# A change to a kernel

A Trainium2 kernel in Tile for eight cores. Each change is traced through the code before it is run; then its result is given, and at the end why.

## The inputs

From the reference program:

~~~python
D_MODEL = 1024
BATCH = 1
SEQ = 256
DEPTH = 1
RET_HEADS = 4
RET_DV = D_MODEL // RET_HEADS
RET_DK = RET_DV // 2
RET_CHUNK = 128
SC_WIDTH = D_MODEL
CONV_WIDTH = 3
NSA_DH = 64
NSA_HEADS = D_MODEL // NSA_DH
NSA_KV_HEADS = 4
NSA_HPG = NSA_HEADS // NSA_KV_HEADS
CMP_BLOCK = 32
CMP_STRIDE = 16
CMP_HIDDEN = 256
SLC_BLOCK = 64
N_SELECT = 16
WINDOW = 512
Q_CHUNK = 64
D_FF = ((8 * D_MODEL // 3 + 127) // 128) * 128
N_BRANCH = 3
EPS = 1e-6
NEG = -1e30
FORCE = 1e6
RET_QK_W = RET_HEADS * RET_DK
RET_V_W = RET_HEADS * RET_DV
NSA_Q_W = NSA_HEADS * NSA_DH
NSA_KV_W = NSA_KV_HEADS * NSA_DH
IN_SPLITS = (RET_QK_W, RET_QK_W, RET_V_W, RET_V_W, SC_WIDTH, SC_WIDTH, SC_WIDTH,
             NSA_Q_W, 6 * NSA_KV_W, 3 * NSA_HEADS, N_BRANCH * D_MODEL)
IN_WIDTH = sum(IN_SPLITS)
IN_OFFSETS = tuple(np.cumsum(IN_SPLITS)[:-1].tolist())
kernel_name = 'hybrid_retention_shortconv_nsa_block'
_drawn_inputs = setup_float32
def setup_float32(seed: int = 0) -> dict:
    key = jax.random.key(0)
    ks = jax.random.split(key, 17)
    nrm = jax.random.normal
    f32 = jnp.float32
    return {
        'x': nrm(ks[0], (BATCH, SEQ, D_MODEL), f32),
        'attn_norm_w': 1.0 + 0.02 * nrm(ks[1], (DEPTH, D_MODEL), f32),
        'w_in': nrm(ks[2], (DEPTH, D_MODEL, IN_WIDTH), f32) * D_MODEL ** -0.5,
        'ret_norm_w': 1.0 + 0.02 * nrm(ks[3], (DEPTH, RET_V_W), f32),
        'w_ret_out': nrm(ks[4], (DEPTH, RET_V_W, D_MODEL), f32) * RET_V_W ** -0.5,
        'sc_conv_w': nrm(ks[5], (DEPTH, CONV_WIDTH, SC_WIDTH), f32) * CONV_WIDTH ** -0.5,
        'w_sc_out': nrm(ks[6], (DEPTH, SC_WIDTH, D_MODEL), f32) * SC_WIDTH ** -0.5,
        'nsa_cmp_pos': 0.02 * nrm(ks[7], (DEPTH, 2, CMP_BLOCK, NSA_DH), f32),
        'nsa_cmp_w1': nrm(ks[8], (DEPTH, 2, CMP_BLOCK * NSA_DH, CMP_HIDDEN), f32) * (CMP_BLOCK * NSA_DH) ** -0.5,
        'nsa_cmp_w2': nrm(ks[9], (DEPTH, 2, CMP_HIDDEN, NSA_DH), f32) * CMP_HIDDEN ** -0.5,
        'w_nsa_out': nrm(ks[10], (DEPTH, NSA_Q_W, D_MODEL), f32) * NSA_Q_W ** -0.5,
        'w_mix_out': nrm(ks[11], (DEPTH, D_MODEL, D_MODEL), f32) * D_MODEL ** -0.5,
        'ffn_norm_w': 1.0 + 0.02 * nrm(ks[12], (DEPTH, D_MODEL), f32),
        'w_ffn_up': nrm(ks[13], (DEPTH, D_MODEL, 2 * D_FF), f32) * D_MODEL ** -0.5,
        'ffn_conv_w': nrm(ks[14], (DEPTH, CONV_WIDTH, 2 * D_FF), f32) * CONV_WIDTH ** -0.5,
        'w_ffn_down': nrm(ks[15], (DEPTH, D_FF, D_MODEL), f32) * D_FF ** -0.5,
        'final_norm_w': 1.0 + 0.02 * nrm(ks[16], (D_MODEL,), f32),
    }
def setup_float32(seed=0):
    import zlib
    import numpy as np
    out = dict(_drawn_inputs(seed))
    spreads = {}
    factors = {'ret_norm_w': 8.0, 'nsa_cmp_pos': 39.574, 'ffn_norm_w': 4.457, 'final_norm_w': 8.161}
    for name, (base, spread) in spreads.items():
        noise = np.random.default_rng([zlib.crc32(name.encode()), seed]).standard_normal(out[name].shape)
        drawn = base * np.exp(spread * noise) if base else spread * noise
        out[name] = __import__('jax').numpy.asarray(drawn.astype(out[name].dtype))
    for name, factor in factors.items():
        out[name] = (out[name] * factor).astype(out[name].dtype)
    return out
def setup_inputs():
    return {k: jnp.asarray(v).astype(jnp.bfloat16) for k, v in setup_float32(0).items()}
~~~

## The kernel

This version passes the check below.

~~~python
import ml_dtypes
import numpy as np
import concourse.bass as bass
from concourse import mybir
from concourse.replica_groups import get_cc_xor_peer_info
BF = mybir.dt.bfloat16
F = mybir.dt.float32
OP = mybir.AluOpType
AF = mybir.ActivationFunctionType
AX = mybir.AxisListType
ET = mybir.EngineType
C8 = ("core_a", "core_b", "hbm")
NEG = -1e30
EPS = 1e-6
def input_shard_spec():
    return {
        "w_ret_out": (None, None, C8),
        "w_sc_out": (None, None, C8),
        "w_nsa_out": (None, None, C8),
        "w_mix_out": (None, None, C8),
        "w_ffn_down": (None, None, C8),
        "sc_conv_w": (None, None, C8),
        "ret_norm_w": (None, C8),
        "ffn_norm_w": (None, C8),
        "final_norm_w": (C8,),
    }
def _tables():
    p = np.arange(128)
    t = np.arange(256, dtype=np.float64)
    theta = 10000.0 ** (-np.linspace(0.0, 1.0, 64))
    ang = theta[:, None] * t[None, :]
    cos = np.concatenate([np.cos(ang)] * 2, 0)
    sin = np.concatenate([np.sin(ang)] * 2, 0)
    perm = np.zeros((128, 128))
    for m in range(64):
        perm[m + 64, m] = -1.0
        perm[m, m + 64] = 1.0
    n = np.arange(16)
    cmask = np.zeros((128, 2, 16))
    any1 = np.zeros((128, 2))
    for tt in range(2):
        tok = tt * 128 + p
        cmask[:, tt, :] = np.where(16 * n[None, :] + 31 <= tok[:, None], 0.0, NEG)
        any1[:, tt] = tok >= 31
    cm = np.repeat(cmask[:, :, None, :], 2, 2)
    cols = [cos, sin, perm, cm.reshape(128, 64), any1]
    tab = np.concatenate(cols, 1)
    off, o = [], 0
    for c in cols:
        off.append(o)
        o += c.shape[1]
    lg = np.log1p(-(2.0 ** (-5.0 - np.arange(4, dtype=np.float64))))
    dt = np.zeros((4, 128, 384))
    q = np.arange(256)
    for h in range(4):
        rel0 = q[None, :] - p[:, None]
        d0 = np.where(rel0 >= 0, np.exp(lg[h] * np.maximum(rel0, 0)), 0.0)
        dt[h, :, 0:256] = d0
        dt[h, :, 256:384] = d0[:, 0:128]
    dt *= 128.0 ** -0.5
    return tab.astype(ml_dtypes.bfloat16), off, dt.astype(ml_dtypes.bfloat16)
MS = [(0, 128), (128, 128), (256, 96)]
WINDOW = 3.0
MANUAL = {ET.PE, ET.SP, ET.Pool, ET.DVE, ET.Activation}
def kernel(tc, ins, outs):
    nc = tc.nc
    tab_np, off, dt_np = _tables()
    tab_d = nc.inline_tensor(tab_np, name="tab")
    dt_d = nc.inline_tensor(dt_np, name="dtab")
    with (
        tc.sbuf_pool(name="sb", bufs=1) as sb,
        tc.psum_pool(name="pz", bufs=3) as pz_pool,
        tc.psum_pool(name="pq", bufs=5) as pq_pool,
    ):
        with tc.manual_schedule(engines=MANUAL):
            _body(tc, nc, ins, outs, tab_np.shape[1], off, tab_d, dt_d, sb, pz_pool, pq_pool)
def _body(tc, nc, ins, outs, tabw, off, tab_d, dt_d, sb, pz_pool, pq_pool):
    V, A, G, T, S = nc.vector, nc.scalar, nc.gpsimd, nc.tensor, nc.sync
    def st(shape, dt, name):
        return sb.tile(shape, dt, name=name)
    def psz(shape, dt=F):
        return pz_pool.tile(shape, dt, name="pz", tag="pz")
    def psq(shape, dt=F):
        return pq_pool.tile(shape, dt, name="pq", tag="pq")
    yall = [st([128, 8, 256], BF, f"yall{b}") for b in range(3)]
    mall = st([128, 2, 8, 128], BF, "mall")
    xall = st([128, 2, 8, 128], BF, "xall")
    ssall = st([128, 8, 2], F, "ssall")
    gall = [st([128, 8, 256], BF, "gall0"), st([128, 8, 256], BF, "gall1"), st([128, 2, 6, 128], BF, "gall2")]
    fall = st([128, 2, 8, 128], BF, "fall")
    fssall = st([128, 8, 2], F, "fssall")
    kvx = st([128, 2, 256], BF, "kvx")
    rqx = st([128, 2, 256], BF, "rqx")
    bsx = st([128, 2, 12], F, "bsx")
    scr = st([128, 256], BF, "scr")
    sbx = st([128, 2, 256], BF, "sbx")
    sgx = st([128, 2, 256], BF, "sgx")
    cxx = st([64, 2, 80], BF, "cxx")
    blkall = st([128, 8, 30], BF, "blkall")
    hall = st([128, 8, 2, 15], BF, "hall")
    shared = yall + [mall, xall, ssall] + gall + [fall, fssall, kvx, rqx, bsx, scr, sbx, sgx, cxx, blkall, hall]
    x = ins["x"][0]
    xt = st([128, 2, 1024], BF, "xt")
    S.dma_start(out=xt[:, 0, :], in_=x[0:128, :])
    A.dma_start(out=xt[:, 1, :], in_=x[128:256, :])
    stA = st([8, 128], BF, "stA")
    A.dma_start(out=stA[:], in_=ins["attn_norm_w"][0].rearrange("(k p) -> k p", p=128))
    r = S.partition_id()
    g = r // 2
    half = r % 2
    vpid = V.partition_id()
    vhalf = vpid % 2
    def slot(t, h):
        return t[:, bass.ds(h, 1), :].rearrange("p a b -> p (a b)")
    win = ins["w_in"][0].rearrange("(k p) n -> p k n", p=128)
    hist = []
    SYNC = mybir.DependencyInfo(mybir.DependencyClass.Sync, mybir.DependencyReason.DATA)
    def load(out, in_, cost, after=None):
        i = S.dma_start(out=out, in_=in_)
        tot = 0.0
        for nm, c in reversed(hist):
            tot += c
            if tot > WINDOW:
                tc.add_manual_dep(i.ins, nm, SYNC)
                break
        if after is not None:
            tc.add_manual_dep(i.ins, after.ins.name, SYNC)
        hist.append((i.ins.name, cost))
    def wload(name, pieces):
        w = st([128, 8, sum(n for _, n in pieces)], BF, name)
        c = 0
        for o, n in pieces:
            ks = (0, 8) if n < 128 else (0, 4, 8)
            for k0, k1 in zip(ks, ks[1:]):
                load(w[:, k0:k1, c:c + n], win[:, k0:k1, bass.ds(o, n)], {6: 0.4, 64: 0.73, 128: 0.73, 256: 0.78}[n])
            c += n
        return w
    wkv = wload("wkv", [(7168 + (2 + j) * 256 + half * 512 + g * 64, 64) for j in range(2)])
    wkc = wload("wkc", [(7168 + half * 256 + g * 64, 64), (8704 + r * 6, 6)])
    wq = wload("wq", [(6144 + r * 128, 128)])
    stP = st([32, 64], BF, "stP")
    load(stP[:], ins["nsa_cmp_pos"][0][bass.ds(half, 1)].rearrange("c l d -> l (c d)"), 0.1)
    wr = wload("wr", [(half * 512 + g * 128, 128)])
    tab = st([128, tabw], BF, "tab_s")
    load(tab[:], tab_d[:], 0.6)
    w1 = st([128, 4, 256], BF, "w1")
    w1v = ins["nsa_cmp_w1"][0].rearrange("c (q j p) h -> p q c j h", p=128, q=8)
    for c in range(2):
        load(w1[:, 2 * c:2 * c + 2, :], w1v[:, bass.ds(r, 1), c].rearrange("p q j h -> p (q j) h"), 0.4)
    wrv = wload("wrv", [(1024 + r * 128, 128)])
    wsb = wload("wsb", [(3072 + g * 256 - half * 1024, 256)])
    stQ = st([5, 128], BF, "stQ")
    load(stQ[0:1, :], ins["ret_norm_w"][:, :], 0.1)
    load(stQ[1:4, :], ins["sc_conv_w"][0], 0.1)
    load(stQ[4:5, :], ins["ffn_norm_w"][:, :], 0.1)
    dT = st([128, 384], BF, "dT")
    load(dT[:], dt_d[:][bass.ds(g, 1)].rearrange("a p n -> p (a n)"), 0.3)
    wsc = wload("wsc", [(4096 + half * 1024 + g * 256, 256)])
    w2 = st([128, 2, 64], BF, "w2")
    load(w2[:], ins["nsa_cmp_w2"][0][bass.ds(half, 1)].rearrange("c (h p) d -> p (c h) d", p=128), 0.2)
    wout = {}
    def oload(nme, after=None):
        w = st([128, 8, 128], BF, nme + "_s")
        load(w[:], ins[nme][0].rearrange("(p k) n -> p k n", k=8), 0.78, after=after)
        wout[nme] = w
    wmg = wload("wmg", [(8752 + half * 1024 + g * 256, 256)])
    wmg2 = wload("wmg2", [(8752 + 2048 + r * 128, 128)])
    stB = st([6, 352], BF, "stB")
    for av in range(2):
        load(stB[av * 3:av * 3 + 3, :], ins["ffn_conv_w"][0][:, bass.ds(av * 2816 + r * 352, 352)], 0.1)
    oload("w_sc_out")
    fnr = st([1, 128], BF, "fnr")
    load(fnr[:], ins["final_norm_w"][:].rearrange("(q f) -> q f", q=1), 0.1)
    wmix = st([128, 8, 128], BF, "wmix")
    wmixd = ins["w_mix_out"][0].rearrange("(p k) n -> p k n", k=8)
    wup = st([128, 8, 2, 352], BF, "wup")
    wupd = ins["w_ffn_up"][0].rearrange("(p k) n -> p k n", k=8)
    def upload(av, h, after):
        load(wup[:, 4 * h:4 * h + 4, av, :], wupd[:, 4 * h:4 * h + 4, bass.ds(av * 2816 + r * 352, 352)], 1.1, after=after)
    wdn = st([128, 3, 8, 128], BF, "wdn")
    cosT = tab[:, off[0]:off[0] + 256]
    sinT = tab[:, off[1]:off[1] + 256]
    perm = tab[:, off[2]:off[2] + 128]
    cmask = tab[:, off[3]:off[3] + 64]
    any1 = tab[:, off[4]:off[4] + 2]
    mhalf = st([128, 2], F, "mhalf")
    ones = st([128, 128], BF, "ones")
    warm = st([128, 256], BF, "warm")
    V.memset(warm[:], 0.0)
    V.memset(ones[:], 1.0)
    V.memset(mhalf[:], -0.5)
    tiny = st([1, 1], F, "tiny")
    epst = st([128, 1], F, "epst")
    V.memset(epst[:], EPS)
    V.memset(tiny[:], 1.0)
    A.activation(tiny[:], tiny[:], AF.Sqrt)
    PcT = st([128, 2, 2, 128], BF, "PcT")
    V.memset(cxx[:], 0.0)
    vc = st([128, 64], BF, "vc")
    G.memset(vc[:], 0.0)
    G.memset(PcT[:], 0.0)
    cm4 = st([128, 4, 128], BF, "cm4")
    V.memset(cm4[:], 0.0)
    uu = st([128, 3, 2, 258], BF, "uu")
    V.memset(uu[:, :, :, 0:2], 0.0)
    gz = st([128, 256], BF, "gz")
    V.memset(gz[:], 0.0)
    u = st([128, 258], BF, "scu")
    V.memset(u[:, 0:2], 0.0)
    ident = st([128, 128], BF, "ident")
    G.affine_select(out=ident[:], in_=ones[:], pattern=[[-1, 128]], base=0, channel_multiplier=1,
                    compare_op=OP.is_equal, fill=0.0)
    def rsqrt(dst, src, scale, eps=EPS):
        V.tensor_scalar(out=dst, in0=src, scalar1=scale, scalar2=eps, op0=OP.mult, op1=OP.add)
        G.tensor_tensor(out=dst, in0=dst, in1=mhalf[:, 0:dst.shape[1]], op=OP.pow)
    PAT = "R (x k) f -> S (R x) k f"
    with tc.collective(replica_groups=[list(range(8))], sems=25, shared_outs=[t[:] for t in shared]) as cc:
        sems = cc.sems
        local = []
        LOC = 20
        def send(dst, src, i, pat=PAT, lsem=False, **kw):
            if pat is PAT:
                kw = dict(sizes=dict(x=16))
            if lsem:
                kw["local_sem"] = sems[LOC]
                local.append((LOC, nc.gpsimd.remote_dma_broadcast_local_sem_inc, src))
            inc = cc.remote_dma_broadcast_einops(dst[:], src, remote_sem=sems[i], repeat=pat, **kw)
            return lambda: cc.wait_inc(sems[i], inc, acquire=[dst[:]])
        def a2a(dst, src, i):
            inc = cc.remote_dma_broadcast_einops(dst[:] if len(dst.shape) == 3 else dst[:].rearrange("p r h n -> p r (h n)"), src,
                                                 remote_sem=sems[i], local_sem=sems[LOC], rearrange="R p S f -> S p R f")
            local.append((LOC, nc.gpsimd.remote_dma_broadcast_local_sem_inc, src))
            return lambda: cc.wait_inc(sems[i], inc, acquire=[dst[:]])
        def settle():
            cc.wait_inc(sems[LOC], sum(n for _, n, _ in local), acquire_for_writing=[src for _, _, src in local],
                        block_collective=True)
        def pair(dst, i, src, dst_of=None, src_of=None):
            if dst_of is None:
                def dst_of(h):
                    return dst[:, h, :]
            for arm in tc.SwitchCoreId([ET.Pool], n=512):
                h = arm.logical % 2
                peer = get_cc_xor_peer_info(arm.logical, 1, node_id_4=arm.node_id_4)
                n_eng = bin(peer.peer_dma_mask).count("1")
                assert n_eng == 16
                cc.remote_dma(dst_of(h), (src_of or dst_of)(h), remote_sem=sems[i], pid=peer.peer_pid,
                              routing_id=peer.peer_routing_id, dma_engine_mask=peer.peer_dma_mask,
                              local_sem=sems[LOC])
            local.append((LOC, 16, src))
            return lambda: cc.wait_inc(sems[i], 16, acquire=[dst[:]])
        G.affine_select(out=cm4[:], in_=cm4[:], pattern=[[0, 4], [-1, 128]], base=0, channel_multiplier=1,
                        compare_op=OP.is_ge, fill=NEG)
        ssq = st([128, 2, 2], F, "ssq")
        junk = st([128, 2, 1024], BF, "junk")
        rstd = st([128, 2], F, "rstd")
        dgx = st([128, 2, 128], BF, "dgx")
        vec = st([128, 8], F, "vec")
        def warm_into(p, n):
            for _ in range(n):
                wi = T.matmul(p[:], lhsT=warm[:, 0:128], rhs=warm[:], start=True, stop=True)
            return wi
        wp = psq([128, 256])
        warm_into(wp, 10)
        pv = psq([128, 32], BF)
        T.transpose(pv[:, 0:8], stA[0:8, :], ident[0:8, 0:8])
        P, PT, nmx, sums, cc_, sview, banks = {}, {}, {}, {}, {}, {}, {}
        banks[0] = [psq([128, 4, 128])]
        sview[0] = [banks[0][0][:, ib, :] for ib in range(4)]
        T.matmul(banks[0][0][:], lhsT=ident[:], rhs=cm4[:], start=True, stop=False)
        warm_into(wp, 2)
        for t in range(2):
            A.activation(junk[:, t, 0:512], xt[:, t, 0:512], AF.Square, accum_out=ssq[:, 0, t:t + 1])
            V.scalar_tensor_tensor(out=junk[:, t, 512:1024], in0=xt[:, t, 512:1024], scalar=1.0, in1=xt[:, t, 512:1024],
                                   op0=OP.mult, op1=OP.mult, accum_out=ssq[:, 1, t:t + 1])
        G.tensor_tensor(out=rstd[:, 0:1], in0=ssq[:, 0, 0:1], in1=ssq[:, 1, 0:1], op=OP.add)
        A.activation(rstd[:, 0:1], rstd[:, 0:1], AF.Sqrt, scale=1.0 / 1024, bias=epst[:])
        V.tensor_tensor(out=rstd[:, 1:2], in0=ssq[:, 0, 1:2], in1=ssq[:, 1, 1:2], op=OP.add)
        A.activation(rstd[:, 1:2], rstd[:, 1:2], AF.Sqrt, scale=1.0 / 1024, bias=epst[:])
        ahalf = A.partition_id() % 2
        for t in range(2):
            V.reciprocal(out=rstd[:, t:t + 1], in_=rstd[:, t:t + 1])
            V.tensor_scalar(out=dgx[:, t, :], in0=ident[:], scalar1=rstd[:, t:t + 1], scalar2=None, op0=OP.mult)
        V.tensor_copy(out=vec[:], in_=pv[:, 0:8])
        hT = st([128, 8, 256], BF, "hT")
        pts = [psq([128, 2, 256]) if k2 == 3 else psz([128, 2, 256]) for k2 in range(4)]
        for t in range(2):
            for kk in range(8):
                T.matmul(pts[kk // 2][:, kk % 2, t * 128:(t + 1) * 128], lhsT=xt[:, t, kk * 128:(kk + 1) * 128], rhs=dgx[:, t, :],
                         start=True, stop=True)
        for k2 in range(4):
            pt = pts[k2]
            for k in range(2):
                kk = k2 * 2 + k
                if k2 % 2 == 0:
                    V.tensor_scalar(out=hT[:, kk, :], in0=pt[:, k, :], scalar1=vec[:, kk:kk + 1], scalar2=None, op0=OP.mult)
                else:
                    A.activation(hT[:, kk, :], pt[:, k, :], AF.Copy, scale=vec[:, kk:kk + 1])
        def zT(w, c0, p=None, n=128):
            if p is None:
                p = psz([128, 256])[0:n, :]
            for k in range(8):
                T.matmul(p, lhsT=w[:, k, c0:c0 + n], rhs=hT[:, k, :], start=(k == 0), stop=(k == 7))
            return p
        def zpair(w):
            p = psz([128, 2, 256])
            for i in range(2):
                zT(w, i * 128, p[:, i, :])
            return p
        zk, zc = psq([128, 256])[:], psq([128, 256])[0:70, :]
        for w, k in ((0, 0), (0, 2), (1, 0), (0, 1), (0, 3), (1, 2), (0, 4), (0, 6), (1, 1), (0, 5), (0, 7), (1, 3), (1, 4), (1, 6),
                     (1, 5), (1, 7)):
            T.matmul((zk, zc)[w], lhsT=(wkv, wkc)[w][:, k, :], rhs=hT[:, k, :], start=(k == 0), stop=(k == 7))
        A.copy(slot(kvx, ahalf), zk)
        wkvx = pair(kvx, 11, kvx[:])
        A.activation(ssq[:, 0, :], ssq[:, 1, :], AF.Exp, scale=0.0)
        ident2 = st([128, 128], BF, "ident2")
        G.tensor_scalar(out=ident2[:], in0=ident[:], scalar1=2.0, scalar2=0.0, op0=OP.mult, op1=OP.add)
        pp_pos = psq([128, 48], BF)
        T.transpose(pp_pos[0:64, 0:32], stP[:], ident[0:32, 0:32])
        posT = st([128, 32], F, "posT")
        V.tensor_copy(out=posT[0:64, :], in_=pp_pos[0:64, 0:32])
        vech = st([128, 5], F, "vech")
        blk = st([128, 16, 15], BF, "blk")
        for par in range(2):
            src = zc[0:64, :]
            sv = bass.AP(src.tensor, src.offset + par, [src.ap[0], [2, 16], [16, 15]])
            pvw = posT[0:64, :].rearrange("d (j l) -> d j l", l=2)[:, :, par:par + 1]
            V.tensor_tensor(out=blk[par * 64:par * 64 + 64], in0=sv, in1=pvw.to_broadcast([64, 16, 15]), op=OP.add)
        A.copy(gz[64:70, :], zc[64:70, :])
        wblk = a2a(blkall, blk[:].rearrange("p (s j) n -> p s (j n)", s=8), 18)
        zq = zT(wq, 0)
        qT = st([64, 2, 256], BF, "qT")
        A.mul(qT[:, 0, :], zq[0:64, :], 0.125)
        V.tensor_scalar(out=qT[:, 1, :], in0=zq[64:128, :], scalar1=0.125, scalar2=None, op0=OP.mult)
        banks[1] = [psq([128, 2, 256]) for _ in range(2)]
        sview[1] = [banks[1][ib // 2][:, ib % 2, :] for ib in range(4)]
        zr = zT(wr, 0)
        raw = st([128, 256], BF, "raw")
        A.copy(raw[:], zr)
        t1 = st([128, 256], F, "rt1")
        t2 = st([128, 256], F, "rt2")
        G.tensor_tensor(out=t1[:], in0=raw[:], in1=cosT, op=OP.mult)
        wkvx()
        for t in range(2):
            nk = 128 * (t + 1)
            P[t] = st([128, 4, nk], BF, f"P{t}")
            nmx[t] = st([128, 4], F, f"nmx{t}")
            sums[t] = st([128, 4], F, f"sums{t}")
            cc_[t] = st([128, 2, 2], F, f"cc{t}")
            for i in range(2):
                out = banks[1][i][:] if t else banks[0][0][:, 2 * i:2 * i + 2, :]
                T.matmul(out, lhsT=qT[:, i, t * 128:(t + 1) * 128], rhs=kvx[0:64, :, 0:nk], start=(t == 1), stop=(t == 0 and i == 1))
        for i in range(2):
            T.matmul(banks[1][i][:, :, 128:256], lhsT=ident[:], rhs=cm4[:, 0:2, :], start=False, stop=True)
        def rowmax(t):
            for n, bk in enumerate(banks[t]):
                w = 4 // len(banks[t])
                V.tensor_reduce(out=nmx[t][:, n * w:n * w + w], in_=bk[:], axis=AX.X, op=OP.max, negate=True)
        def exps(t, ibs=range(4)):
            for ib in ibs:
                A.activation(P[t][:, ib, :], sview[t][ib], AF.Exp, bias=nmx[t][:, ib:ib + 1], accum_out=sums[t][:, ib:ib + 1])
        def pnorm(t):
            V.reciprocal(out=sums[t][:], in_=sums[t][:])
            V.tensor_tensor(out=cc_[t][:], in0=sums[t][:].rearrange("p (i b) -> p i b", i=2), in1=gat[:, t, :, 1:3], op=OP.mult)
        def pscale(t, eng, ibs):
            for ib in ibs:
                eng.tensor_scalar(out=P[t][:, ib, :], in0=P[t][:, ib, :], scalar1=cc_[t][:, ib // 2, ib % 2:ib % 2 + 1],
                                  scalar2=1.0, op0=OP.mult, op1=OP.mult)
        psw = psq([128, 256])
        T.matmul(psw[:], lhsT=perm, rhs=raw[:], start=True, stop=True)
        pvt = psq([128, 3, 2, 64], BF)
        for kt in range(2):
            for b in range(2):
                T.transpose(pvt[:, kt, b, :], kvx[64:128, b, kt * 128:(kt + 1) * 128], ident[64:128, 64:128])
        for t in range(2):
            T.transpose(pvt[:, 2, t, :], gz[64:128, t * 128:(t + 1) * 128], ident[64:128, 64:128])
        wblk()
        ph = psz([128, 2, 2, 4, 15])
        hp = st([128, 4, 2, 2, 15], BF, "hp")
        for c in range(2):
            for h in range(2):
                for j in range(2):
                    rhs = blkall[:].rearrange("p (g c) f -> p c g f", c=2)[:, c, :, j * 15:(j + 1) * 15]
                    T.matmul(ph[:, c, h], lhsT=w1[:, 2 * c + j, h * 128:(h + 1) * 128], rhs=rhs, start=(j == 0), stop=(j == 1))
        for c in range(2):
            A.copy(hp[:, :, c], ph[:, c].rearrange("p h g n -> p g h n"))
        wh = a2a(hall, hp[:].rearrange("p g c h n -> p (g c) (h n)"), 19)
        rowmax(0)
        exps(0)
        gat = st([128, 2, 2, 3], F, "gat")
        vsw = st([128, 2, 128], BF, "vsw")
        V.tensor_tensor(out=t2[:], in0=psw[:], in1=sinT, op=OP.mult)
        V.tensor_tensor(out=slot(rqx, vhalf), in0=t1[:], in1=t2[:], op=OP.add)
        wrq = pair(rqx, 12, rqx[:])
        rowmax(1)
        rv = st([128, 2, 128], BF, "rv")
        prv = psz([128, 2, 128])
        for t in range(2):
            for k in range(8):
                T.matmul(prv[:, t, :], lhsT=hT[:, k, t * 128:(t + 1) * 128], rhs=wrv[:, k, :], start=(k == 0), stop=(k == 7))
        A.copy(rv[:], prv[:])
        A.activation(gat[:].rearrange("p t i b -> p t (i b)"), pvt[:, 2, :, 0:6], AF.Tanh, scale=0.5)
        A.copy(vsw[:].rearrange("p k (b d) -> p k b d", b=2), pvt[:, 0:2])
        wrq()
        pvec = psq([128, 8], BF)
        T.transpose(pvec[:, 0:5], stQ[:], ident[0:5, 0:5])
        vec2 = st([128, 5], F, "vec2")
        V.tensor_copy(out=vec2[:], in_=pvec[:, 0:5])
        dgs = st([128, 3, 128], BF, "dgs")
        for tap in range(3):
            G.tensor_scalar(out=dgs[:, tap, :], in0=ident[:], scalar1=vec2[:, 1 + tap:2 + tap], scalar2=1.0,
                            op0=OP.mult, op1=OP.mult)
        psb = zpair(wsb)
        exps(1)
        V.tensor_scalar(out=gat[:], in0=gat[:], scalar1=0.5, scalar2=0.5, op0=OP.mult, op1=OP.add)
        pnorm(0)
        pscale(0, V, range(4))
        sbs = st([128, 256], BF, "sbs")
        A.copy(sbs[:], slot(psb, 1 - ahalf))
        wsbx = pair(sbx, 15, sbs[:], src_of=lambda h: sbs[:])
        A.copy(slot(sbx, ahalf), slot(psb, ahalf))
        pS, po, ptp = psq([128, 384]), psq([128, 2, 128]), psq([128, 4, 128], BF)
        T.matmul(pS[:, 0:256], lhsT=rqx[:, 1, 0:128], rhs=rqx[:, 0, :], start=True, stop=True)
        T.matmul(pS[:, 256:384], lhsT=rqx[:, 1, 128:256], rhs=rqx[:, 0, 128:256], start=True, stop=True)
        sT = st([128, 384], BF, "sT")
        hx = st([128, 2, 15], F, "hx")
        hu = st([128, 2, 15], F, "hu")
        hb = st([128, 2, 15], BF, "hb")
        V.tensor_tensor(out=sT[:], in0=pS[:], in1=dT[:], op=OP.mult)
        wh()
        V.tensor_reduce(out=hx[:], in_=hall[:].rearrange("p r h n -> p h n r"), axis=AX.X, op=OP.add)
        V.tensor_tensor(out=hu[:], in0=hx[:], in1=hx[:], op=OP.mult)
        V.scalar_tensor_tensor(out=hu[:], in0=hu[:], scalar=1.0 / 0.044715, in1=hx[:], op0=OP.add, op1=OP.mult)
        A.activation(hu[:], hu[:], AF.Tanh, scale=0.7978845608028654 * 0.044715)
        pnorm(1)
        pscale(1, G, (3,))
        for t in range(2):
            G.tensor_scalar(out=gat[:, t, :, 0], in0=gat[:, t, :, 0], scalar1=any1[:, t:t + 1], scalar2=1.0, op0=OP.mult, op1=OP.mult)
        V.scalar_tensor_tensor(out=hb[:], in0=hu[:], scalar=1.0, in1=hx[:], op0=OP.add, op1=OP.mult)
        pscx = psz([128, 2, 256])
        zT(wsc, 0, pscx[:, 0, :])
        for ib in range(4):
            T.transpose(ptp[:, ib, :], P[0][:, ib, :], ident[:])
        T.matmul(po[:, 0, :], lhsT=sT[:, 0:128], rhs=rv[:, 0, :], start=True, stop=True)
        T.matmul(po[:, 1, :], lhsT=sT[:, 128:256], rhs=rv[:, 0, :], start=True, stop=False)
        T.matmul(po[:, 1, :], lhsT=sT[:, 256:384], rhs=rv[:, 1, :], start=False, stop=True)
        for k in range(4):
            T.matmul(pscx[:, 1, :], lhsT=wsc[:, k, 128:256], rhs=hT[:, k, :], start=(k == 0), stop=False)
        PA = st([128, 4, 3, 128], BF, "PA")
        A.copy(PA[:, :, 0, :], ptp[:])
        pk = psq([128, 128])
        for h in range(2):
            T.matmul(pk[0:64, 0:15], lhsT=w2[:, h, :], rhs=hb[:, h, :], start=(h == 0), stop=(h == 1))
        for h in range(2):
            T.matmul(pk[0:15, 64:128], lhsT=hb[:, h, :], rhs=w2[:, h, :], start=(h == 0), stop=(h == 1))
        for k in range(4, 8):
            T.matmul(pscx[:, 1, :], lhsT=wsc[:, k, 128:256], rhs=hT[:, k, :], start=False, stop=(k == 7))
        A.mul(cxx[:, bass.ds(ahalf, 1), 0:15].rearrange("p a b -> p (a b)"), pk[0:64, 0:15], 0.5)
        A.mul(cxx[0:15, bass.ds(ahalf, 1), 16:80].rearrange("p a b -> p (a b)"), pk[0:15, 64:128], 0.5)
        wc = pair(cxx, 10, cxx[:])
        bst = st([128, 2, 6], F, "bst")
        for t in range(2):
            V.bn_stats(out=bst[:, t, :], in_=po[:, t, :])
        V.tensor_copy(out=slot(bsx, vhalf), in_=bst[:].rearrange("p t s -> p (t s)"))
        wbs = pair(bsx, 13, bsx[:])
        pscale(1, V, (0, 1, 2))
        scs = st([128, 256], BF, "scs")
        sci = A.copy(scs[:], slot(pscx, 1 - ahalf))
        wscr = pair(scr, 14, scs[:], lambda h: scr[:], lambda h: scs[:])
        oload("w_ret_out", after=sci)
        oload("w_nsa_out", after=sci)
        ptq = [psq([128, 2, 2, 128], BF) for _ in range(2)]
        for i in range(2):
            for b in range(2):
                for kt in range(2):
                    T.transpose(ptq[i][:, b, kt, :], P[1][:, i * 2 + b, kt * 128:(kt + 1) * 128], ident[:])
        wsbx()
        rth = st([128, 256], F, "rth")
        sgT = st([128, 256], F, "sgT")
        A.activation(rth[:], sbx[:, 1, :], AF.Tanh, scale=0.5)
        A.copy(PA[:, 0:2, 1:3, :], ptq[0][:])
        wbs()
        rmv = st([128, 2, 2], F, "rmv")
        rr = st([128, 2], F, "rr")
        nb = st([128, 2], F, "nb")
        yr = st([128, 2, 128], BF, "yr")
        for t in range(2):
            V.bn_aggr(out=rmv[:, t, :], in_=bsx[:, :, t * 6:t * 6 + 6])
        rsqrt(rr[:], rmv[:, :, 1], 1.0)
        pmg = psz([128, 2, 256])
        def mg0(k0, k1):
            for k in range(k0, k1):
                T.matmul(pmg[:, 0, :], lhsT=wmg[:, k, 0:128], rhs=hT[:, k, :], start=(k == 0), stop=(k == 7))
        mg0(0, 4)
        sc_ps = psq([128, 2, 2, 16])
        T.matmul(sc_ps[:], lhsT=ident[:], rhs=cmask, start=True, stop=False)
        wc()
        for t in range(2):
            for i in range(2):
                T.matmul(sc_ps[:, t, i, 0:15], lhsT=qT[:, i, t * 128:(t + 1) * 128], rhs=cxx[:, 0, 0:15], start=False,
                         stop=(t == 1 and i == 1))
        mg0(4, 8)
        wscr()
        V.tensor_tensor(out=u[:, 2:258], in0=slot(pscx, vhalf), in1=scr[:], op=OP.mult)
        scm = st([128, 2, 2, 15], F, "scm")
        nmc = st([128, 2, 2, 1], F, "nmc")
        smc = st([128, 2, 2, 1], F, "smc")
        Pc = st([128, 2, 2, 15], BF, "Pc")
        V.tensor_reduce(out=nmc[:], in_=sc_ps[:, :, :, 0:15], axis=AX.X, op=OP.max, negate=True)
        V.tensor_tensor(out=scm[:], in0=sc_ps[:, :, :, 0:15], in1=nmc[:].to_broadcast([128, 2, 2, 15]), op=OP.add)
        A.activation(scm[:], scm[:], AF.Exp)
        names = ("w_nsa_out", "w_sc_out", "w_ret_out")
        ymine = [st([128, 256], BF, f"ym{b}") for b in range(3)]
        wy = [None] * 3
        V.scalar_tensor_tensor(out=nb[:], in0=rmv[:, :, 0], scalar=-1.0, in1=rr[:], op0=OP.mult, op1=OP.mult)
        V.scalar_tensor_tensor(out=sgT[:], in0=rth[:], scalar=1.0, in1=sbx[:, 1, :], op0=OP.add, op1=OP.mult)
        V.tensor_scalar(out=vech[:], in0=vec2[:], scalar1=0.5, scalar2=None, op0=OP.mult)
        V.tensor_copy(out=vc[0:15, :], in_=cxx[0:15, 1, 16:80])
        for t in range(2):
            A.activation(yr[:, t, :], po[:, t, :], AF.Identity, scale=rr[:, t:t + 1], bias=nb[:, t:t + 1])
        A.copy(PA[:, 2:4, 1:3, :], ptq[1][:])
        pcv, pyr = psq([128, 256]), psq([128, 256], BF)
        for tap in range(3):
            T.matmul(pcv[:], lhsT=dgs[:, tap, :], rhs=u[:, tap:tap + 256], start=(tap == 0), stop=(tap == 2))
        V.tensor_tensor(out=ymine[1][:], in0=pcv[:], in1=sbx[:, 0, :], op=OP.mult)
        wy[1] = send(yall[1], ymine[1][:], 1, lsem=True)
        V.tensor_reduce(out=smc[:], in_=scm[:], axis=AX.X, op=OP.add)
        V.reciprocal(out=smc[:], in_=smc[:])
        V.tensor_tensor(out=smc[:], in0=smc[:], in1=gat[:, :, :, 0:1], op=OP.mult)
        V.tensor_tensor(out=Pc[:], in0=scm[:], in1=smc[:].to_broadcast([128, 2, 2, 15]), op=OP.mult)
        zT(wmg, 128, pmg[:, 1, :])
        sgs = st([128, 256], BF, "sgs")
        A.activation(sgs[:], slot(pmg, 1 - ahalf), AF.Tanh, scale=0.5)
        A.activation(slot(sgx, ahalf), slot(pmg, ahalf), AF.Tanh, scale=0.5)
        wsg = pair(sgx, 16, sgs[:], src_of=lambda h: sgs[:])
        for t in range(2):
            T.transpose(pyr[:, t * 128:(t + 1) * 128], yr[:, t, :], ident[:])
        zg2 = psz([128, 256])[:]
        def zgm(k0, k1):
            for k in range(k0, k1):
                T.matmul(zg2, lhsT=wmg2[:, k, :], rhs=hT[:, k, :], start=(k == 0), stop=(k == 7))
        zgm(0, 2)
        pct, oT = psq([128, 2, 2, 128], BF), psq([128, 256])
        for i in range(2):
            for t in range(2):
                T.transpose(pct[0:15, i, t, :], Pc[:, t, i, :], ident[:])
        V.scalar_tensor_tensor(out=ymine[2][:], in0=pyr[:], scalar=vech[:, 0:1], in1=sgT[:], op0=OP.mult, op1=OP.mult)
        wy[2] = send(yall[2], ymine[2][:], 2, lsem=True)
        A.copy(PcT[0:15], pct[0:15])
        zgm(2, 3)
        for i in range(2):
            o = oT[i * 64:(i + 1) * 64, :]
            for b in range(2):
                T.matmul(o, lhsT=vsw[:, 0, b * 64:(b + 1) * 64], rhs=PA[:, i * 2 + b, 0:2, :], start=(b == 0), stop=False)
                T.matmul(o[:, 128:256], lhsT=vsw[:, 1, b * 64:(b + 1) * 64], rhs=PA[:, i * 2 + b, 2, :], start=False, stop=False)
        for i in range(2):
            T.matmul(oT[i * 64:(i + 1) * 64, :], lhsT=vc[:], rhs=PcT[:, i], start=False, stop=True)
        A.copy(ymine[0][:], oT[:])
        wy[0] = send(yall[0], ymine[0][:], 0, lsem=True)
        zgm(3, 8)
        sg0 = st([128, 256], F, "sg0")
        gi = A.activation(sg0[:], zg2, AF.Tanh, scale=0.5)
        A.activation(tiny[:], tiny[:], AF.Silu)
        load(wmix[:], wmixd, 0.8, after=gi)
        upload(0, 0, gi)
        xo = st([128, 2, 128], BF, "xo")
        V.tensor_copy(out=xo[:], in_=xt[:, :, bass.ds(vpid * 128, 128)])
        sgv = (sg0[:], sgx[:, 1, :], sgx[:, 0, :])
        wsg()
        mb = {}
        def oproj(b):
            p = psq([128, 256])
            for k in range(8):
                T.matmul(p[:], lhsT=wout[names[b]][:, k, :], rhs=yall[b][:, k, :], start=(k == 0), stop=(k == 7))
            t_ = st([128, 256], BF, f"mb{b}")
            V.scalar_tensor_tensor(out=t_[:], in0=sgv[b], scalar=1.0, in1=p[:], op0=OP.add, op1=OP.mult)
            mb[b] = t_
        wy[1]()
        oproj(1)
        wy[2]()
        mb2 = st([128, 256], BF, "mb2")
        for t in range(2):
            c = slice(t * 128, (t + 1) * 128)
            p = psq([128, 128])
            for k in range(8):
                T.matmul(p[:], lhsT=wout[names[2]][:, k, :], rhs=yall[2][:, k, c], start=(k == 0), stop=(k == 7))
            V.scalar_tensor_tensor(out=mb2[:, c], in0=sgv[2][:, c], scalar=1.0, in1=p[:], op0=OP.add, op1=OP.mult)
            V.tensor_tensor(out=mb2[:, c], in0=mb2[:, c], in1=mb[1][:, c], op=OP.add)
        wy[0]()
        mmine = st([128, 256], BF, "mmine")
        m0 = st([128, 256], BF, "m0")
        wm = []
        for t in range(2):
            c = slice(t * 128, (t + 1) * 128)
            p = psq([128, 128])
            for k in range(8):
                T.matmul(p[:], lhsT=wout[names[0]][:, k, :], rhs=yall[0][:, k, c], start=(k == 0), stop=(k == 7))
            V.scalar_tensor_tensor(out=m0[:, c], in0=sg0[:, c], scalar=1.0, in1=p[:], op0=OP.add, op1=OP.mult)
            mi = V.tensor_tensor(out=mmine[:, c], in0=m0[:, c], in1=mb2[:, c], op=OP.add)
            wm.append(send(mall[:, t], mmine[:, c], (3, 21)[t]))
        upload(0, 1, mi)
        pf = psq([128, 3, 16], BF)
        for m, (c0, n) in enumerate(MS):
            T.transpose(pf[0:n, m, 0:6], stB[:, c0:c0 + n], ident[0:6, 0:6])
        fcw = st([128, 3, 6], F, "fcw")
        V.tensor_copy(out=fcw[:, 0:2, :], in_=pf[:, 0:2, 0:6])
        V.tensor_copy(out=fcw[0:96, 2, :], in_=pf[0:96, 2, 0:6])
        dg = st([128, 3, 3, 128], BF, "dg")
        for m, (c0, c) in enumerate(MS):
            for tap in range(3):
                o, sc = dg[0:c, m, tap, 0:c], fcw[0:c, m, 3 + tap:4 + tap]
                if tap == 0:
                    A.activation(o, ident[0:c, 0:c], AF.Copy, scale=sc)
                else:
                    V.tensor_scalar(out=o, in0=ident[0:c, 0:c], scalar1=sc, scalar2=None, op0=OP.mult)
        pwt = psz([128, 256])
        warm_into(pwt, 7)
        pm = [psq([128, 128]) for _ in range(2)]
        for t in range(2):
            T.matmul(pm[t][:], lhsT=xo[:, t, :], rhs=ident2[:], start=True, stop=False)
        pfn = psq([128, 128])
        T.matmul(pfn[:], lhsT=ones[0:1, :], rhs=fnr[:], start=True, stop=True)
        fnw = st([128, 128], F, "fnw")
        A.copy(fnw[:], pfn[:])
        xw = st([128, 256], BF, "xw")
        sq = st([128, 256], BF, "sq")
        xmine = st([128, 256], BF, "xmine")
        wx = []
        for t in range(2):
            c = slice(t * 128, (t + 1) * 128)
            wm[t]()
            for k in range(8):
                T.matmul(pm[t][:], lhsT=wmix[:, k, :], rhs=mall[:, t, k, :], start=False, stop=(k == 7))
            xi = V.tensor_scalar(out=xw[:, c], in0=pm[t][:], scalar1=vech[:, 4:5], scalar2=None, op0=OP.mult)
            wx.append(send(xall[:, t], xw[:, c], (4, 22)[t]))
            A.activation(sq[:, c], pm[t][:], AF.Square, scale=0.5)
        warm_into(pwt, 3)
        pss = psq([128, 2])
        for t in range(2):
            T.matmul(pss[:, t:t + 1], lhsT=sq[:, t * 128:(t + 1) * 128], rhs=ones[:, 0:1], start=True, stop=True)
        ssm = st([128, 2], F, "ssm")
        si = V.tensor_copy(out=ssm[:], in_=pss[:])
        ws = send(ssall, ssm[:], 5, "R p f -> S p R f")
        for t in range(2):
            V.tensor_scalar(out=xmine[:, t * 128:(t + 1) * 128], in0=pm[t][:], scalar1=0.5, scalar2=None, op0=OP.mult)
        upload(1, 0, si)
        upload(1, 1, si)
        wdnd = ins["w_ffn_down"][0].rearrange("(R c) n -> R c n", R=8)
        for R in range(8):
            load(wdn[R * 16:R * 16 + 16, 0:2, :, :].rearrange("x m k n -> x m (k n)"),
                 wdnd[R, 0:256, :].rearrange("(m x k) n -> x m (k n)", m=2, k=8), 0.25)
        for R in range(8):
            (A if R < 5 else S).dma_start(out=wdn[R * 16:R * 16 + 16, 2, 0:6, :].rearrange("x k n -> x (k n)"),
                                          in_=wdnd[R, 256:352, :].rearrange("(x k) n -> x (k n)", k=6))
        rbc = st([128, 256], F, "rbc")
        gt = st([128, 3, 256], BF, "gt")
        th = {}
        def up(p, m, av, k0, k1, t=None):
            c0, n = MS[m]
            o = p[0:n, :] if t is None else p[0:n, t * 128:(t + 1) * 128]
            for k in range(k0, k1):
                T.matmul(o, lhsT=wup[:, k, av, c0:c0 + n], rhs=xall[:, :, k, :] if t is None else xall[:, t, k, :], start=(k == 0),
                         stop=(k == 7))
        def ev(m, av, p):
            c = MS[m][1]
            V.tensor_tensor(out=uu[0:c, m, av, 2:258], in0=p[0:c, :], in1=rbc[0:c, :], op=OP.mult)
        def conv(m):
            c = MS[m][1]
            p = psq([128, 256])
            for tap in range(3):
                T.matmul(p[0:c, :], lhsT=dg[0:c, m, tap, 0:c], rhs=uu[0:c, m, 1, tap:tap + 256], start=(tap == 0), stop=(tap == 2))
            return p
        def conv_a0(m):
            c = MS[m][1]
            th[m] = st([128, 256], F, f"fth{m}")
            A.activation(th[m][0:c, :], uu[0:c, m, 0, 0:256], AF.Copy, scale=fcw[0:c, m, 0:1])
        def conv_a(m):
            c = MS[m][1]
            for tap in (1, 2):
                V.scalar_tensor_tensor(out=th[m][0:c, :], in0=uu[0:c, m, 0, tap:tap + 256], scalar=fcw[0:c, m, tap:tap + 1],
                                       in1=th[m][0:c, :], op0=OP.mult, op1=OP.add)
        def silu_a(m):
            c = MS[m][1]
            A.activation(th[m][0:c, :], th[m][0:c, :], AF.Silu)
        wg = [None] * 3
        def glu_v(m, p):
            c = MS[m][1]
            V.tensor_tensor(out=gt[0:c, m, :], in0=th[m][0:c, :], in1=p[0:c, :], op=OP.mult)
            wg[m] = send(gall[m], gt[0:c, m, :], 6 + m)
        p00, p10, p20, p01, p11 = psz([128, 256]), psz([128, 256]), psz([128, 256]), psq([128, 256]), psq([128, 256])
        warm_into(p20, 1)
        wx[0]()
        for h in range(2):
            up(p00, 0, 0, 4 * h, 4 * h + 4, 0)
            up(p10, 1, 0, 4 * h, 4 * h + 4, 0)
        wx[1]()
        up(p00, 0, 0, 0, 8, 1)
        up(p10, 1, 0, 0, 8, 1)
        ws()
        r2 = st([128, 2], F, "r2")
        V.tensor_reduce(out=r2[:], in_=ssall[:].rearrange("p r t -> p t r"), axis=AX.X, op=OP.add)
        rsqrt(r2[:], r2[:], 1.0 / 1024)
        dr = st([128, 2, 128], BF, "dr")
        for t in range(2):
            V.tensor_scalar(out=dr[:, t, :], in0=ident[:], scalar1=r2[:, t:t + 1], scalar2=None, op0=OP.mult)
        up(p20, 2, 0, 0, 2)
        pbc = psq([128, 256])
        for t in range(2):
            T.matmul(pbc[:, t * 128:(t + 1) * 128], lhsT=ones[:], rhs=dr[:, t, :], start=True, stop=True)
        A.copy(rbc[:], pbc[:])
        up(p20, 2, 0, 2, 8)
        ev(0, 0, p00)
        conv_a0(0)
        ev(1, 0, p10)
        conv_a0(1)
        up(p01, 0, 1, 0, 8)
        conv_a(0)
        silu_a(0)
        ev(2, 0, p20)
        conv_a0(2)
        ev(0, 1, p01)
        up(p11, 1, 1, 0, 6)
        conv_a(1)
        silu_a(1)
        cv0 = conv(0)
        up(p11, 1, 1, 6, 8)
        glu_v(0, cv0)
        ev(1, 1, p11)
        p21 = psz([128, 256])
        up(p21, 2, 1, 0, 3)
        conv_a(2)
        silu_a(2)
        cv1 = conv(1)
        glu_v(1, cv1)
        up(p21, 2, 1, 3, 8)
        A.activation(tiny[:], tiny[:], AF.Sqrt)
        for t in range(2):
            c = slice(t * 128, (t + 1) * 128)
            V.tensor_tensor(out=uu[0:96, 2, 1, 2 + t * 128:130 + t * 128], in0=p21[0:96, c], in1=rbc[0:96, c], op=OP.mult)
        n2 = MS[2][1]
        pd = [psq([128, 128]) for _ in range(2)]
        wg2 = []
        def down(m, t, k0, k1):
            for k in range(k0, k1):
                T.matmul(pd[t][:], lhsT=gall[2][:, t, k, :] if m == 2 else gall[m][:, k, t * 128:(t + 1) * 128], rhs=wdn[:, m, k, :],
                         start=False, stop=(m == 2 and k == 5))
        for t in range(2):
            c = slice(t * 128, (t + 1) * 128)
            p = psq([128, 128])
            for tap in range(3):
                T.matmul(p[0:n2, :], lhsT=dg[0:n2, 2, tap, 0:n2], rhs=uu[0:n2, 2, 1, t * 128 + tap:t * 128 + tap + 128],
                         start=(tap == 0), stop=(tap == 2))
            V.tensor_tensor(out=gt[0:n2, 2, c], in0=th[2][0:n2, c], in1=p[0:n2, :], op=OP.mult)
            wg2.append(send(gall[2][:, t], gt[0:n2, 2, c], (8, 24)[t]))
        for t in range(2):
            T.matmul(pd[t][:], lhsT=xmine[:, t * 128:(t + 1) * 128], rhs=ident[:], start=True, stop=False)
        wg[0]()
        for t in range(2):
            down(0, t, 0, 2)
        for t in range(2):
            down(0, t, 2, 8)
        wg[1]()
        for t in range(2):
            down(1, t, 0, 8)
            wg2[t]()
            down(2, t, 0, 6)
        pay = st([128, 2, 128], BF, "pay")
        fss = st([128, 2], F, "fss")
        fj = st([128, 2, 128], F, "fj")
        wf = [None] * 2
        def payload(t):
            V.tensor_tensor(out=pay[:, t, :], in0=pd[t][:], in1=fnw[:], op=OP.mult)
            wf[t] = send(fall[:, t], pay[:, t, :], (9, 23)[t], "R p f -> S p R f")
        def square(t):
            A.activation(fj[:, t, :], pd[t][:], AF.Square, accum_out=fss[:, t:t + 1])
        square(0)
        payload(0)
        square(1)
        wfs = send(fssall, fss[:], 17, "R p f -> S p R f")
        payload(1)
        wfs()
        fr = st([128, 2], F, "fr")
        V.tensor_reduce(out=fr[:], in_=fssall[:].rearrange("p r t -> p t r"), axis=AX.X, op=OP.add)
        A.activation(fr[:], fr[:], AF.Sqrt, scale=1.0 / 1024, bias=epst[:])
        V.reciprocal(out=fr[:], in_=fr[:])
        settle()
        wf[0]()
        wf[1]()
    ob = st([128, 2, 8, 128], BF, "ob")
    def scaled(eng, t, q0, q1):
        src = fall[:, t, q0:q1, :]
        dst = ob[:, t, q0:q1, :]
        if eng is A:
            A.activation(dst, src, AF.Copy, scale=fr[:, t:t + 1])
        else:
            eng.tensor_scalar(out=dst, in0=src, scalar1=fr[:, t:t + 1], scalar2=1.0, op0=OP.mult, op1=OP.mult)
    def store(eng, t, q0, q1):
        eng.dma_start(out=outs[0][0][t * 128:(t + 1) * 128, q0 * 128:q1 * 128],
                      in_=ob[:, t, q0:q1, :].rearrange("p r f -> p (r f)"))
    scaled(V, 0, 0, 4)
    scaled(V, 0, 4, 8)
    scaled(A, 1, 4, 6)
    scaled(G, 1, 6, 8)
    scaled(V, 1, 0, 4)
    store(S, 0, 0, 4)
    store(S, 0, 4, 8)
    store(S, 1, 0, 8)
~~~

## The check

Each version is built for the chip and then run in the instruction-level simulator with its race detector on. The run must end, and the outputs must be finite and agree with the reference within bounds. A version can fail by a data race, a semaphore race, a deadlock, NaN or inf, wrong values, a read of memory that it has not written, or a refusal by the build. The simulator fills memory that was never written with NaN and refuses most reads of bytes that still belong to an earlier tile. Tile gives a tile its slot at its first write; tiles of one tag take their slots in the order in which the code first writes them, while other ready work may be reordered; a deadlock over slots is found when the kernel is built.

## Change 1, to the kernel above

~~~diff
--- before.py
+++ after.py
@@ -605,10 +605,10 @@
         fcw = st([128, 3, 6], F, "fcw")
         V.tensor_copy(out=fcw[:, 0:2, :], in_=pf[:, 0:2, 0:6])
         V.tensor_copy(out=fcw[0:96, 2, :], in_=pf[0:96, 2, 0:6])
-        dg = st([128, 3, 3, 128], BF, "dg")
-        for m, (c0, c) in enumerate(MS):
+        dg = st([128, 4, 3, 128], BF, "dg")
+        for m, c, mm, av in ((0, 128, 0, 1), (1, 128, 1, 1), (3, 96, 2, 0), (2, 96, 2, 1)):
             for tap in range(3):
-                o, sc = dg[0:c, m, tap, 0:c], fcw[0:c, m, 3 + tap:4 + tap]
+                o, sc = dg[0:c, m, tap, 0:c], fcw[0:c, mm, 3 * av + tap:3 * av + tap + 1]
                 if tap == 0:
                     A.activation(o, ident[0:c, 0:c], AF.Copy, scale=sc)
                 else:
@@ -634,6 +634,7 @@
             xi = V.tensor_scalar(out=xw[:, c], in0=pm[t][:], scalar1=vech[:, 4:5], scalar2=None, op0=OP.mult)
             wx.append(send(xall[:, t], xw[:, c], (4, 22)[t]))
             A.activation(sq[:, c], pm[t][:], AF.Square, scale=0.5)
+        A.activation(tiny[:], tiny[:], AF.Sqrt)
         warm_into(pwt, 3)
         pss = psq([128, 2])
         for t in range(2):
@@ -661,27 +662,30 @@
             for k in range(k0, k1):
                 T.matmul(o, lhsT=wup[:, k, av, c0:c0 + n], rhs=xall[:, :, k, :] if t is None else xall[:, t, k, :], start=(k == 0),
                          stop=(k == 7))
-        def ev(m, av, p):
+        def ev(m, av, p, r=None):
             c = MS[m][1]
-            V.tensor_tensor(out=uu[0:c, m, av, 2:258], in0=p[0:c, :], in1=rbc[0:c, :], op=OP.mult)
-        def conv(m):
+            V.tensor_tensor(out=uu[0:c, m, av, 2:258], in0=p[0:c, :], in1=(rbc if r is None else r)[0:c, :], op=OP.mult)
+        def conv(m, av=1):
             c = MS[m][1]
             p = psq([128, 256])
             for tap in range(3):
-                T.matmul(p[0:c, :], lhsT=dg[0:c, m, tap, 0:c], rhs=uu[0:c, m, 1, tap:tap + 256], start=(tap == 0), stop=(tap == 2))
+                T.matmul(p[0:c, :], lhsT=dg[0:c, m if av else 3, tap, 0:c], rhs=uu[0:c, m, av, tap:tap + 256], start=(tap == 0),
+                         stop=(tap == 2))
             return p
         def conv_a0(m):
             c = MS[m][1]
             th[m] = st([128, 256], F, f"fth{m}")
             A.activation(th[m][0:c, :], uu[0:c, m, 0, 0:256], AF.Copy, scale=fcw[0:c, m, 0:1])
-        def conv_a(m):
+        def conv_a(m, eng):
             c = MS[m][1]
             for tap in (1, 2):
-                V.scalar_tensor_tensor(out=th[m][0:c, :], in0=uu[0:c, m, 0, tap:tap + 256], scalar=fcw[0:c, m, tap:tap + 1],
+                eng.scalar_tensor_tensor(out=th[m][0:c, :], in0=uu[0:c, m, 0, tap:tap + 256], scalar=fcw[0:c, m, tap:tap + 1],
                                        in1=th[m][0:c, :], op0=OP.mult, op1=OP.add)
-        def silu_a(m):
+        def silu_a(m, src=None):
             c = MS[m][1]
-            A.activation(th[m][0:c, :], th[m][0:c, :], AF.Silu)
+            if src is not None:
+                th[m] = st([128, 256], F, f"fth{m}")
+            A.activation(th[m][0:c, :], (th[m] if src is None else src)[0:c, :], AF.Silu)
         wg = [None] * 3
         def glu_v(m, p):
             c = MS[m][1]
@@ -695,44 +699,46 @@
             up(p10, 1, 0, 4 * h, 4 * h + 4, 0)
         wx[1]()
         up(p00, 0, 0, 0, 8, 1)
-        up(p10, 1, 0, 0, 8, 1)
+        up(p10, 1, 0, 0, 6, 1)
         ws()
         r2 = st([128, 2], F, "r2")
         V.tensor_reduce(out=r2[:], in_=ssall[:].rearrange("p r t -> p t r"), axis=AX.X, op=OP.add)
-        rsqrt(r2[:], r2[:], 1.0 / 1024)
+        A.activation(r2[:], r2[:], AF.Sqrt, scale=1.0 / 1024, bias=epst[:])
+        A.activation(tiny[:], tiny[:], AF.Silu)
+        V.reciprocal(out=r2[:], in_=r2[:])
         dr = st([128, 2, 128], BF, "dr")
         for t in range(2):
-            V.tensor_scalar(out=dr[:, t, :], in0=ident[:], scalar1=r2[:, t:t + 1], scalar2=None, op0=OP.mult)
-        up(p20, 2, 0, 0, 2)
+            (V, G)[t].tensor_scalar(out=dr[:, t, :], in0=ident[:], scalar1=r2[:, t:t + 1], scalar2=1.0, op0=OP.mult, op1=OP.mult)
         pbc = psq([128, 256])
         for t in range(2):
             T.matmul(pbc[:, t * 128:(t + 1) * 128], lhsT=ones[:], rhs=dr[:, t, :], start=True, stop=True)
+        up(p10, 1, 0, 6, 8, 1)
+        up(p20, 2, 0, 0, 8)
+        ev(0, 0, p00, pbc)
+        ev(1, 0, p10, pbc)
+        conv_a0(0)
         A.copy(rbc[:], pbc[:])
-        up(p20, 2, 0, 2, 8)
-        ev(0, 0, p00)
-        conv_a0(0)
-        ev(1, 0, p10)
         conv_a0(1)
+        conv_a(1, G)
         up(p01, 0, 1, 0, 8)
-        conv_a(0)
+        conv_a(0, V)
         silu_a(0)
         ev(2, 0, p20)
-        conv_a0(2)
         ev(0, 1, p01)
-        up(p11, 1, 1, 0, 6)
-        conv_a(1)
+        up(p11, 1, 1, 0, 3)
+        ca2 = conv(2, 0)
         silu_a(1)
+        silu_a(2, ca2)
+        up(p11, 1, 1, 3, 6)
         cv0 = conv(0)
+        glu_v(0, cv0)
         up(p11, 1, 1, 6, 8)
-        glu_v(0, cv0)
         ev(1, 1, p11)
         p21 = psz([128, 256])
-        up(p21, 2, 1, 0, 3)
-        conv_a(2)
-        silu_a(2)
+        up(p21, 2, 1, 0, 5)
         cv1 = conv(1)
         glu_v(1, cv1)
-        up(p21, 2, 1, 3, 8)
+        up(p21, 2, 1, 5, 8)
         A.activation(tiny[:], tiny[:], AF.Sqrt)
         for t in range(2):
             c = slice(t * 128, (t + 1) * 128)
~~~

### Trace

1. The hunks, in order.
 - `dg` grows from `[128, 3, 3, 128]` to `[128, 4, 3, 128]`. The new plane 3 holds the a-side taps of block 2, and the `fcw` column becomes `3 * av + tap`.
 - A Sqrt on `tiny` is added on A before `warm_into(pwt, 3)`.
 - `ev` takes an optional multiplier tile `r`. `conv` takes `av`, `conv_a` takes an engine, and `silu_a` takes a source.
 - `r2` moves from `rsqrt` to A Sqrt plus V reciprocal. `dr[:, 1]` goes to G.
 - `pbc` (tag pq) becomes an operand of two `ev` calls before `A.copy(rbc[:], pbc[:])`.
 - `conv_a(1, G)` runs on G. A new pq tile `ca2` replaces `conv_a0(2)` and `conv_a(2)`. The matmul splits and the place of `glu_v(0)` move.

2. The `dg` tuples by hand.
 - (0,128,0,1) reads `fcw` columns 3, 4, 5 into plane 0. (1,128,1,1) does the same for plane 1.
 - (3,96,2,0) reads `fcw[0:96, 2, 0..2]` into plane 3. (2,96,2,1) reads columns 3..5 into plane 2.
 - `fcw[0:96, 2, :]` is copied from `pf[0:96, 2, 0:6]`, so all six columns exist.
 - `conv(2, 0)` takes `dg[0:96, 3, tap, 0:96]`, which is written for each tap, and `uu[0:96, 2, 0, tap:tap+256]`. Columns 0..1 come from the memset and 2..257 from `ev(2, 0, p20)`.
 - Plane size is 3·128·2 = 768 bytes per partition, a small growth. No unwritten byte is read here.

3. Does the new root change values? Before, the result was (mean + EPS) to the power -0.5. Now it is Sqrt(scale·x + `epst`), then `V.reciprocal`. `epst` was set to EPS by V at the start. The formula is the same, and the final norm's `fr` is computed this way too. The Trainium skill gives sqrt a measured maximum of 58 ULP, which is small beside bf16. The table touches through `tiny` do not enter the data.

4. `dr[:, 1, :]` on G: `ident`, `r2` and `dr` are all SBUF, with multiply by 1.0 as the second operation. G touches no PSUM there. Value and shape [128,128] agree with the old line.

5. Slots of tag pq, 5 buffers. First writes from `pm` onward: pm0, pm1, pfn, pss, pbc, p01, p11, ca2, cv0, cv1, then the two block-2 conv tiles, then pd0 and pd1.
 - p01, p11, ca2 and cv0 can take the slots of pm0 and pm1 (free after the `xmine` lines), pfn (read by the `fnw` copy) and pss (read by the `ssm` copy), all released long before.
 - cv1 follows pbc, whose last reader is the `rbc` copy on A. That copy stands after `conv_a0(0)`, which needs only `ev(0, 0)`.
 - The block-2 conv tiles, pd0 and pd1 can take the slots of p01 and p11, freed by `ev(0, 1)` and `ev(1, 1)`, of ca2 (freed by `silu_a(2, ca2)`) and of cv0 (freed by `glu_v(0)`).
 - Every release is ahead of the reuse, so the extra tile closes no cycle.

6. Tag pz, 3 buffers: pwt, then p20 by its warm matmul, then p00; p10 follows pwt, and p21 comes after. p21 needs p20 or p00 released, and both `ev` calls precede it. Splitting `up(p10, 1, 0, 6, 8, 1)` after the `pbc` matmuls leaves k=6,7 with start False in p10's own bank. `pbc` sits in another bank, so its start clears nothing of p10.

7. Cross-engine waits around the new order.
 - V runs ev00, ev10, the two taps of conv_a(0), ev20, ev01. A runs conv_a0(0), the rbc copy, conv_a0(1), silu 0, silu 1, silu 2.
 - PE reaches `ca2` after p11 k=0..2, and `ca2` needs ev20, which needs p20 and rbc. `cv0` needs ev01. `glu_v(0)` needs silu 0 and cv0. G's taps need conv_a0(1).
 - Each edge points to something earlier, with no cycle. No semaphore index or count in `sems` changes.

8. `conv_a(1, G)`: `uu`, `fcw` and `th[1]` are SBUF, so G's lack of a PSUM port does not matter. Both taps use the same partitions of `th[1]`, and Tile tracks that dependence. Is `scalar_tensor_tensor` an operation G offers? The Trainium skill does not say, so this point stays open as a smaller risk.

9. `silu_a(2, ca2)` creates `th[2]` and writes rows 0..95 from PSUM on A, one PSUM operand. The later `gt[0:n2, 2, c]` line reads rows 0..95 only. Nothing unwritten is read.

10. Now the operands of the two changed `ev` calls. `ev(0, 0, p00, pbc)` becomes `V.tensor_tensor(out=uu[0:128, 0, 0, 2:258], in0=p00[0:128, :], in1=pbc[0:128, :], op=OP.mult)`.
 - `p00` is `psz([128, 256])`, a PSUM tile. `pbc` is `psq([128, 256])`, a PSUM tile too. Both are full tensor inputs of [128, 256], not pointer scalars.
 - Formerly in1 was `rbc`, a bf16 SBUF copy. Does an SBUF copy still stand between them? `A.copy(rbc[:], pbc[:])` now comes after both calls, and `r` is `pbc` itself, so no.
 - The Trainium skill's PSUM page allows a VectorE instruction at most one tensor input from PSUM; given two, trn2 reads the second as zeros with no error.
 - `ev(1, 0, p10, pbc)` has the same form.

11. Consequence if it ran as the chip does: `uu[:, 0, 0, 2:258]` and `uu[:, 1, 0, 2:258]` would be zero, so th[0] and th[1] would be zero, Silu would give zero, and `gt` blocks 0 and 1 would vanish: 256 of 352 hidden columns per core. The output would stay finite and be wrong. If the build tests operands against that rule, it refuses the instruction before any run. The printed lines do not show the builder's test.

12. Weighing: slots, order, indices and written bytes hold. The two-PSUM-input multiply is certain on every schedule. It is an operand form the hardware does not allow, so the build is the first place to meet it; finite wrong values are the second. The engine choice in step 8 would meet the build as well. The forecast is a refusal at build time, with wrong values next most likely.

Verdict before the run: the build refuses it (chance of passing: 14 in 100).

### Result

The version was refused by the build.

~~~text
AssertionError: tensor_tensor: in0 and in1 cannot both be in PSUM; an instruction reads at most one non-scalar input from PSUM (copy one to SBUF first)
~~~

## Trying a fix

Step 10 already found this fault: `ev(0, 0, p00, pbc)` hands `tensor_tensor` the PSUM tiles `p00` and `pbc` as in0 and in1, and `ev(1, 0, p10, pbc)` repeats the slip. Both calls need the SBUF tile `rbc`, so its copy must be written before them.

~~~diff
--- before.py
+++ after.py
@@ -715,8 +715,8 @@
         up(p10, 1, 0, 6, 8, 1)
         up(p20, 2, 0, 0, 8)
-        ev(0, 0, p00, pbc)
-        ev(1, 0, p10, pbc)
+        A.copy(rbc[:], pbc[:])
+        ev(0, 0, p00)
+        ev(1, 0, p10)
         conv_a0(0)
-        A.copy(rbc[:], pbc[:])
         conv_a0(1)
         conv_a(1, G)
~~~

Each `ev` now reads one PSUM tile and the bf16 tile `rbc`, which the copy on A fills first. The copy needs only `pbc`, and it frees that slot sooner, so `cv1` gains no new wait. The refusal came before `conv_a(1, G)` was reached, so a missing or restricted `scalar_tensor_tensor` on G could still be hidden. That is the main remaining risk; the slots, counts and the extra plane of `dg` were followed in the trace and hold. A pass is more likely than not. Chance of passing: 73 in 100.

The patched version was refused by the build.

~~~text
ValueError: I-4459: Engine Pool is invalid for TensorScalarPtr instruction. Must be DVE. A scalar_tensor_tensor runs only on the Vector engine (DVE), and the compiler refuses the program. Use nc.vector.scalar_tensor_tensor
~~~

### A second try, on top of the first

The first fault is gone: the `tensor_tensor` refusal no longer appears, and another fault that it hid now shows, the point step 8 left open. The message says that engine Pool is invalid for the TensorScalarPtr instruction and that a `scalar_tensor_tensor` runs only on DVE. The change gave `conv_a` the argument `eng` and called `conv_a(1, G)`, so both taps of block 1 were issued as `G.scalar_tensor_tensor`; `conv_a(0, V)` is legal. A repair that keeps block 1 on G can form `th + uu * fcw` with operations that G already performs in this kernel. A `tensor_scalar` into an fp32 scratch tile and a `tensor_tensor` add do that. Passing V instead would be shorter but would undo the move of block 1 off the Vector engine. No other `scalar_tensor_tensor` is sent to G.

~~~diff
--- before.py
+++ after.py
@@ -679,7 +679,14 @@
         def conv_a(m, eng):
             c = MS[m][1]
+            if eng is G:
+                tp = st([128, 256], F, f"ftp{m}")
             for tap in (1, 2):
-                eng.scalar_tensor_tensor(out=th[m][0:c, :], in0=uu[0:c, m, 0, tap:tap + 256], scalar=fcw[0:c, m, tap:tap + 1],
-                                       in1=th[m][0:c, :], op0=OP.mult, op1=OP.add)
+                if eng is G:
+                    G.tensor_scalar(out=tp[0:c, :], in0=uu[0:c, m, 0, tap:tap + 256], scalar1=fcw[0:c, m, tap:tap + 1],
+                                    scalar2=1.0, op0=OP.mult, op1=OP.mult)
+                    G.tensor_tensor(out=th[m][0:c, :], in0=tp[0:c, :], in1=th[m][0:c, :], op=OP.add)
+                else:
+                    eng.scalar_tensor_tensor(out=th[m][0:c, :], in0=uu[0:c, m, 0, tap:tap + 256], scalar=fcw[0:c, m, tap:tap + 1],
+                                             in1=th[m][0:c, :], op0=OP.mult, op1=OP.add)
         def silu_a(m, src=None):
             c = MS[m][1]
~~~

G already runs `tensor_scalar` with a per-partition scalar and an in-place `tensor_tensor` elsewhere, so both forms should build. All operands are SBUF, and product and sum stay fp32. The scratch tile adds 1024 bytes per partition, which should fit. Four G instructions wait only for `ev(1, 0)` and `conv_a0(1)` and precede the send of `glu_v(0)`, so no cycle arises. Values, slots or a race in the reordered part remain the risk, since no version with this order has run yet. Chance of passing: 83 in 100.

The patched version passed the check.

The patched version passed the check; it was not run on a chip. Together the two patches cure both refusals for the check. They give up the direct read of `pbc` by `ev`, with the order that let `ev(0, 0)` and `ev(1, 0)` run ahead of the `rbc` copy, and the single-instruction taps on G. Another place to mend is `conv_a(1, G)`, where V would also have been legal. The new argument `r` is left without a caller.

## Why change 1 failed

Two rules decide the case. The first is in the first message and also on the Trainium skill's PSUM page: a VectorE instruction takes at most one tensor input from PSUM. Before the change, `A.copy(rbc[:], pbc[:])` stood ahead of the first `ev`, so the multiplier came from SBUF. The second is in the second message: a `scalar_tensor_tensor` runs only on the Vector engine. Before the change, `conv_a` had V written into it, which kept its taps legal.

On a chip. The build refuses this version, so no program exists and nothing reaches a chip.

The trace in hindsight. The forecast was right, and by the real cause: step 10 decided it, and step 12 ranked it. Step 6 leaves open which released slot p21 takes, and the outcome does not rest on it. The result settles step 11's doubt whether the builder tests the operands. Step 8's doubt, `scalar_tensor_tensor` on G, was settled by the first try: the build refuses it. The trace called it a smaller risk, but it was a second fault that alone would have stopped the build. The order and slots of steps 5 to 7 were run only as the patched version has them, with the `rbc` copy first, and passed.

To carry over. When a change feeds a matmul result straight into a VectorE instruction in place of its SBUF copy, check the pool of any other tensor input: at most one may be a PSUM tile, and a pointer scalar does not count. When it moves an instruction to another engine, check that the engine has that instruction.
